# A change to a kernel

A Trainium2 kernel in Tile for eight cores. Each change is traced through the code before it is run; then its result is given, and at the end why.

## The inputs

From the reference program:

~~~python
D_MODEL = 1024
BATCH = 1
SEQ = 128
DEPTH = 1
DEC_BATCH = 1
DEC_SEQ = 512
PAST_LEN = 256
GRID_W = 64
N_HEADS = 8
HEAD_DIM = 64
V_HEAD_DIM = 2 * HEAD_DIM
Q_WIDTH = N_HEADS * 2 * HEAD_DIM
ATTN_WIDTH = N_HEADS * V_HEAD_DIM
ROPE_AXIS_DIM = HEAD_DIM // 2
ROPE_BASE = 10000.0
Q_BLOCK = 128
CHUNK = 128
GMLP_WIDTH = D_MODEL
N_GMLP_GROUPS = 8
GMLP_GROUP_DIM = GMLP_WIDTH // N_GMLP_GROUPS
N_EXPERTS = 16
EC_CAPACITY_FACTOR = 2
D_EXPERT = 2048
IN_WIDTH = 2 * Q_WIDTH + ATTN_WIDTH + 2 * GMLP_WIDTH + 2 * D_MODEL
EPS = 1e-6
kernel_name = "hybrid_diffattn_gmlp_ecmoe_prefix_step"
_drawn_inputs = setup_float32
def setup_float32(seed: int = 0) -> dict:
    key = jax.random.key(0)
    ks = jax.random.split(key, 32)
    f32 = jnp.float32
    nrm = lambda k, shape, s: jax.random.normal(k, shape, f32) * s
    D = D_MODEL
    return {
        'x_prompt': nrm(ks[0], (BATCH, SEQ, D), 1.0),
        'x_sample': nrm(ks[1], (DEC_BATCH, DEC_SEQ, D), 1.0),
        'cache_k': nrm(ks[2], (DEC_BATCH, DEPTH, PAST_LEN, N_HEADS, 2, HEAD_DIM), 1.0),
        'cache_v': nrm(ks[3], (DEC_BATCH, DEPTH, PAST_LEN, N_HEADS, V_HEAD_DIM), 1.0),
        'c': nrm(ks[4], (DEC_BATCH, D), 1.0),
        'c_ctx': nrm(ks[5], (D,), 1.0),
        'w_ada': nrm(ks[6], (DEPTH, D, 6 * D), D ** -0.5),
        'b_ada': nrm(ks[7], (DEPTH, 6 * D), 0.02),
        'norm1_g': 1.0 + nrm(ks[8], (DEPTH, D), 0.02),
        'norm2_g': 1.0 + nrm(ks[9], (DEPTH, D), 0.02),
        'w_in': nrm(ks[10], (DEPTH, D, IN_WIDTH), D ** -0.5),
        'q_norm_g': 1.0 + nrm(ks[11], (DEPTH, HEAD_DIM), 0.02),
        'k_norm_g': 1.0 + nrm(ks[12], (DEPTH, HEAD_DIM), 0.02),
        'lambda_q1': nrm(ks[13], (DEPTH, HEAD_DIM), 0.1),
        'lambda_k1': nrm(ks[14], (DEPTH, HEAD_DIM), 0.1),
        'lambda_q2': nrm(ks[15], (DEPTH, HEAD_DIM), 0.1),
        'lambda_k2': nrm(ks[16], (DEPTH, HEAD_DIM), 0.1),
        'subln_g': 1.0 + nrm(ks[17], (DEPTH, V_HEAD_DIM), 0.02),
        'gmlp_ln_g': 1.0 + nrm(ks[18], (DEPTH, GMLP_WIDTH), 0.02),
        'gmlp_ln_b': nrm(ks[19], (DEPTH, GMLP_WIDTH), 0.02),
        'w_spatial': nrm(ks[20], (DEPTH, N_GMLP_GROUPS, CHUNK, CHUNK), CHUNK ** -0.5),
        'b_spatial': 1.0 + nrm(ks[21], (DEPTH, N_GMLP_GROUPS, CHUNK), 0.02),
        'w_out': nrm(ks[22], (DEPTH, D, D), D ** -0.5),
        'w_router': nrm(ks[23], (DEPTH, D, N_EXPERTS), D ** -0.5),
        'w_gate_e': nrm(ks[24], (DEPTH, N_EXPERTS, D, D_EXPERT), D ** -0.5),
        'w_up_e': nrm(ks[25], (DEPTH, N_EXPERTS, D, D_EXPERT), D ** -0.5),
        'w_down_e': nrm(ks[26], (DEPTH, N_EXPERTS, D_EXPERT, D), D_EXPERT ** -0.5),
    }
def setup_float32(seed=0):
    import zlib
    import numpy as np
    out = dict(_drawn_inputs(seed))
    spreads = {}
    factors = {'norm1_g': 3.367,
     'norm2_g': 2.952,
     'q_norm_g': 8.0,
     'k_norm_g': 3.112,
     'lambda_q1': 4.781,
     'lambda_k1': 5.044,
     'lambda_q2': 4.768,
     'lambda_k2': 4.994,
     'subln_g': 3.882,
     'gmlp_ln_g': 5.567,
     'gmlp_ln_b': 5.296,
     'b_spatial': 4.607}
    for name, (base, spread) in spreads.items():
        noise = np.random.default_rng([zlib.crc32(name.encode()), seed]).standard_normal(out[name].shape)
        drawn = base * np.exp(spread * noise) if base else spread * noise
        out[name] = __import__('jax').numpy.asarray(drawn.astype(out[name].dtype))
    for name, factor in factors.items():
        out[name] = (out[name] * factor).astype(out[name].dtype)
    return out
def setup_inputs():
    return {k: jnp.asarray(v).astype(jnp.bfloat16) for k, v in setup_float32(0).items()}
~~~

## The kernel

This version passes the check below. Parts that the changes do not touch are left out, as marked.

~~~python
import numpy as np
import concourse.bass as bass
from concourse import mybir
BF = mybir.dt.bfloat16
F32 = mybir.dt.float32
F16 = mybir.dt.float16
ALU = mybir.AluOpType
ACT = mybir.ActivationFunctionType
AX = mybir.AxisListType.X
GROUPS = [list(range(8))]
EPS = 1e-6
KB = 1024
I32 = mybir.dt.int32
DEP = mybir.DependencyInfo(mybir.DependencyClass.Sync, mybir.DependencyReason.DATA)
# ... lines 15 to 27 left out
def _rope_tables():
    row = np.repeat(np.arange(8), 64).astype(np.float32)
    col = np.tile(np.arange(64), 8).astype(np.float32)
# ... lines 31 to 38 left out
def kernel(tc, ins, outs):
    nc = tc.nc
    V, S, P, T = nc.vector, nc.scalar, nc.gpsimd, nc.tensor
# ... lines 42 to 50 left out
    W0 = [0, 32 * KB, 64 * KB, 96 * KB, 128 * KB]
    S2, S3, S4 = W0[2], W0[3], W0[4]
    RS = 160 * KB
    from contextlib import ExitStack
    with ExitStack() as st:
        pool = st.enter_context(tc.tile_pool(name="arena", bufs=1))
        ET = mybir.EngineType
        pp = st.enter_context(tc.tile_pool(name="ps", bufs=4, space=bass.MemoryType.PSUM))
        def at(off, shape, dt, name):
            return pool.tile(shape, dt, name=name, offset=off)
        sz = {BF: 2, F16: 2, F32: 4, I32: 4}
        FLB = RS + 19 * KB + 512
        cur = {"p": RS, "f": FLB, "l": FLB + 18 * KB, "t": FLB + 18 * KB}
        lim = {"p": FLB, "f": 212480, "l": FLB + 26 * KB + 256, "t": 212480}
        def al(shape, dt, name, c="p"):
            n = int(np.prod(shape[1:])) * sz[dt]
            n = (n + 31) // 32 * 32
            o = cur[c]
            cur[c] += n
            assert cur[c] <= lim[c], (name, c, cur[c] - lim[c], cur)
            return at(o, shape, dt, name)
        def pa(shape, dt, name="pa"):
            return pp.tile(shape, dt, name=name, tag="a", bufs=4)
        def pb(shape, dt, name="pb"):
            return pp.tile(shape, dt, name=name, tag="b", bufs=2)
# ... lines 76 to 78 left out
        fifo = []
        def stream(out, in_, cost=0.1, room=3.3, after=None):
            d = nc.sync.dma_start(out=out, in_=in_)
            if after is not None:
                tc.add_manual_dep(d.ins, after.ins.name, DEP, reason="gives way to an exchange")
            left = room - cost
            for e, c in reversed(fifo):
                left -= c
                if left < 0:
                    tc.add_manual_dep(d.ins, e.ins.name, DEP, reason="bounded queue")
# ... lines 89 to 92 left out
        S.dma_start(out=crow[0:8], in_=ins["c"][0].rearrange("(k p) -> k p", p=128))
        S.dma_start(out=crow[8:16], in_=ins["c_ctx"][:].rearrange("(k p) -> k p", p=128))
        miscT = al([128, 202], F32, "miscT")
        S.dma_start(out=miscT[:], in_=misc_c[:])
# ... lines 97 to 100 left out
        S.dma_start(out=vrow[0:48], in_=ins["b_ada"][0].rearrange("(k p) -> k p", p=128))
        S.dma_start(out=vrow[48:56], in_=ins["norm1_g"][0].rearrange("(k p) -> k p", p=128))
        S.dma_start(out=vrow[56:64], in_=ins["norm2_g"][0].rearrange("(k p) -> k p", p=128))
        S.dma_start(out=vrow[64:65], in_=ins["b_spatial"][0])
        brow = al([128, 768], BF, "brow", "f")
        P.dma_start(out=brow[:, 0:64], in_=ins["q_norm_g"][:].to_broadcast([128, 64]))
        P.dma_start(out=brow[:, 64:128], in_=ins["k_norm_g"][:].to_broadcast([128, 64]))
        def late_rows():
            for i, nm in enumerate(("lambda_q1", "lambda_q2", "lambda_k1", "lambda_k2")):
                P.dma_start(out=brow[:, 128 + 64 * i:192 + 64 * i], in_=ins[nm][:].to_broadcast([128, 64]))
# ... lines 111 to 116 stand in the diff
        ada_src = ins["w_ada"][0].rearrange("(k p) n -> p k n", p=128)
        x = [at(S2 + (12 + 2 * g) * KB, [128, 1024], BF, f"x{g}") for g in range(5)]
        for g in range(4):
            stream(x[g][:], ins["x_sample"][0][g * 128:(g + 1) * 128, :], 0.8, 99)
        stream(wada[:], ada_src[:, :, bass.ds(pid * 256, 256)], 1.6, 99)
# ... lines 122 to 139 left out
        stream(vaug[:, 0:2, 0:128], ins["cache_v"][0, 0].rearrange("(t p) h d -> p t (h d)", p=128), 0.36, 5)
        wada2 = at(S2 + 4 * KB, [128, 8, 512], BF, "wada2")
        for i in range(4):
            stream(wada2[:, 2 * i:2 * i + 2], ada_src[:, 2 * i:2 * i + 2, bass.ds(pid * 512 + 2048, 512)], 0.8, 4)
        wr = al([128, 8, 16], BF, "wr", "f")
# ... lines 145 to 158 stand in the diff
                    for c in range(2):
                        stream(t[c][:], src[k * 128:(k + 1) * 128, c * 1024:(c + 1) * 1024], 0.8, after=after)
                ts.append(t)
        wo = at(S4 + 8 * KB, [128, 8, 1024], BF, "wo")
# ... lines 163 to 171 stand in the diff
            ag(dst, src, "R (g i) f -> S (R i) g f", sizes={"i": 16})
        nrt = {}
        def rsqrt(*a, **k):
            for f in rsqrt_steps(*a, **k):
                f()
        def rsqrt_steps(out, in_, scale, name, c="f"):
            sh = list(in_.shape)
            w = al([128] + [int(np.prod(sh[1:]))], F32, "rw" + name, c)[0:sh[0]]
            y = al([128] + [int(np.prod(sh[1:]))], F32, "ry" + name, c)[0:sh[0]]
            z = al([128] + [int(np.prod(sh[1:]))], F32, "rz" + name, c)[0:sh[0]]
            if len(sh) == 3:
                w, y, z = (a.rearrange("p (a b) -> p a b", b=sh[2]) for a in (w, y, z))
            steps = [
                lambda: V.tensor_scalar(w, in_, scale, EPS, ALU.mult, ALU.add),
                lambda: V.tensor_scalar(y.bitcast(I32), w.bitcast(I32), 1, None, ALU.logical_shift_right),
                lambda: V.tensor_scalar(y.bitcast(I32), y.bitcast(I32), -1.0, float(0x5F3759DF), ALU.mult, ALU.add),
            ]
            for dst in (y, out):
                steps += [
                    lambda: V.tensor_tensor(z, y, y, ALU.mult),
                    lambda: V.scalar_tensor_tensor(z, z, -0.5, w, ALU.mult, ALU.mult),
# ... lines 193 to 198 stand in the diff
        cs = al([16, 128], F32, "cs", "f")
        act(ce[:], crow[:], ACT.Tanh, scale=0.5)
        V.scalar_tensor_tensor(cs[:], ce[:], 1.0, crow[:], ALU.add, ALU.mult)
# ... lines 202 to 207 left out
        def ada(w, nb, name):
            ps = pa([128, nb, 2], F32)
            for b in range(nb):
                for k in range(8):
                    T.matmul(ps[:, b, :], lhsT=w[:, k, b * 128:(b + 1) * 128], rhs=condT[:, :, k], start=(k == 0), stop=(k == 7))
            loc = al([128, nb * 2], F32, name + "l", "f")
            act(loc[:], ps[:].rearrange("p a b -> p (a b)"), ACT.Copy)
            allv = al([128, 8, nb * 2], F32, name + "g", "f")
            ag(allv[:], loc[:], "R p f -> S p R f")
            return allv[:].rearrange("p r (b c) -> p (r b) c", c=2)
        hT = at(S3, [128, 8, 640], F16, "hT")
# ... lines 219 to 232 left out
        dg = [at(S3 + (14 * KB + 256 * g), [128, 128], F16, f"dg{g}") for g in range(5)]
# ... lines 234 to 241 left out
        for k in range(8):
            if k < 4:
                ph = pa([128, 512], F32)[:]
            elif k % 2 == 0:
                pbt = pb([128, 2, 512], F32)
                ph = pbt[:, 0]
            else:
                ph = pbt[:, 1]
# ... lines 250 to 252 left out
        m1 = al([128, 16, 2], F32, "m1", "f")
# ... lines 254 to 276 left out
        subg = al([128, 128], F32, "subg", "f")
# ... lines 278 to 287 stand in the diff
            for k in range(max(len(q) for q in seqs)):
                for q in seqs:
                    if k < len(q):
                        q[k]()
        kv = al([128, 2, 128], BF, "kv")
# ... lines 293 to 303 stand in the diff
            sq = pool.tile([128, 256], F32, name=f"sq{t % 2}", offset=S3 + 10 * KB + (t % 2) * KB)
            act(raw[t][:], pq[:].rearrange("p (a s d) -> p a s d", a=3, s=2), ACT.Copy)
            act(sq[:], pq[:, 0:256], ACT.Square)
            st1[t] = sq
            P.tensor_copy(vaug[:, 2 + t, 0:128], raw[t][:, 2].rearrange("p s d -> p (s d)"))
        def qkv_mm(t):
            pq = pa([128, 384], F32)
            for k in range(8):
                T.matmul(pq[:], lhsT=hT[:, k, t * 128:(t + 1) * 128], rhs=winq[:, k, :], start=(k == 0), stop=(k == 7))
            qkv_out(t, pq)
# ... lines 314 to 319 left out
        def qkv_sum(t):
            V.tensor_reduce(s4[:, 0, t, :], st1[t][:].rearrange("p (a b) -> p a b", a=4), AX, ALU.add)
# ... lines 322 to 346 left out
        def qkv_tr(t):
            qk = st1[t, "qk"]
            pk = pb([64, 4, 128], F16)
            for a in range(2):
                for s in range(2):
                    T.transpose(pk[:, a * 2 + s, :], qk[:, a, s, :], identh[:])
            if t == 4:
                V.tensor_copy(qTp[0:64], pk[:, 0:2, :])
# ... lines 355 to 370 stand in the diff
            act(junk[:], gz[:, t, :], ACT.Square, accum_out=gst[:, t, 1:2])
        lsum = al([128, 2], F32, "lsum", "f")
        nlam = al([128, 1], F32, "nlam")
        sq_v(ssx[:, 4:5], x[4][:], sqj[1][:])
# ... lines 375 to 381 stand in the diff
        rsq = rsqrt_steps(s4[:, 1, 0:4, :], s4[:, 0, 0:4, :], 1.0 / 64, "q0")
        zipped(rsq, [lambda: None, lambda: qkv_add(0), lambda: None, lambda: qkv_add(1), lambda: None, lambda: qkv_add(2), lambda: None, lambda: qkv_add(3)])
# ... lines 384 to 386 left out
        pk = pb([64, 4, 128], BF)
# ... lines 388 to 392 left out
        gates(1)
        pws = pa([128, 128], BF)
        T.transpose(pws[:], wsp[:], identb[:])
        wspT = al([128, 128], BF, "wspT", "f")
# ... lines 397 to 404 stand in the diff
        bo = al([65, 128], BF, "bo", "f")
# ... lines 406 to 411 left out
        load("g", 0)
# ... lines 413 to 425 stand in the diff
        def put_max(t):
            qt, kt_, q0, nk = qk_of(t)
            pm = pa([128, 128], F16)
            T.transpose(pm[64:66, :], mxs[:, t, :], identh[:])
            V.tensor_copy(qt[64:66, :, q0:q0 + 128], bcast(pm[64:66, :].unsqueeze(1), [2, 2, 128]))
        def probs(t, *fill):
            fill = [f for g in fill for f in g]
            qt, kt_, q0, nk = qk_of(t)
            PT = pool.tile([128, 2 * nk, 128], F16, name=f"PT{t}", offset=S3 + (10 + 3 * t) * KB if t < 4 else S3 + 29 * KB + 512)
            ch = [(s, j) for s in range(2) for j in range(nk)]
            for c0 in range(0, 2 * nk, 4):
                c1 = min(2 * nk, c0 + 4)
# ... lines 438 to 455 stand in the diff
            if nk == 1:
                return [lambda: (piece(0, [0]), piece(1, [0]))]
# ... lines 458 to 464 stand in the diff
            def b():
                po = st1[t, "po"]
                if on_act:
                    V.tensor_tensor(rl[:, 1:2], rl[:, 1:2], nlam[:], ALU.mult)
                    act(u[:], po[:, 1, 0:128], ACT.Copy, scale=rl[:, 1:2])
                else:
                    V.tensor_scalar(u[:], po[:, 1, 0:128], rl[:, 1:2], nlam[:], ALU.mult, ALU.mult)
            def c():
                po = st1[t, "po"]
                V.scalar_tensor_tensor(oN[:, t, :], po[:, 0, 0:128], rl[:, 0:1], u[:], ALU.mult, ALU.add)
            def d():
                if on_act:
                    act(u[:], oN[:, t, :], ACT.Square, accum_out=so[:, 0, col[t]:col[t] + 1])
                else:
                    V.scalar_tensor_tensor(u[:], oN[:, t, :], 1.0, oN[:, t, :], ALU.mult, ALU.mult, accum_out=so[:, 0, col[t]:col[t] + 1])
            return [a, b, c, d]
        col = {0: 0, 1: 1, 4: 2, 2: 3, 3: 4}
# ... lines 482 to 515 stand in the diff
            P.tensor_tensor(gu[:, t, :], gu[:, t, :], tb[:], ALU.mult)
            P.tensor_scalar(tb[:], tg[:, t, 0:128], 1.0, None, ALU.add)
            P.tensor_tensor(ta[:, t, :], tb[:], subg[:], ALU.mult)
# ... lines 519 to 521 left out
        def behind(inst, k=0):
            tc.add_manual_dep(inst.ins, gate_inst[k].ins.name, DEP, reason="after the exchange")
# ... lines 524 to 528 left out
        lnorm = [
            lambda: gate_inst.append(V.tensor_reduce(gs[:].rearrange("p a b -> p (a b)"), gsa[:].rearrange("p r f -> p f r"), AX, ALU.add)),
            lambda: V.tensor_scalar(gs[:], gs[:], 1.0 / 1024, None, ALU.mult),
            lambda: V.tensor_tensor(mu2[:], gs[:, :, 0], gs[:, :, 0], ALU.mult),
            lambda: V.tensor_tensor(mu2[:], gs[:, :, 1], mu2[:], ALU.subtract),
# ... lines 534 to 581 stand in the diff
        P.tensor_tensor(m2[:, 16:24, :], m2[:, 16:24, :], bcast(vT[:, 56:64].unsqueeze(2), [128, 8, 2]), ALU.mult)
        P.tensor_scalar(m2[:, 0:8, :], m2[:, 0:8, :], 64.0, None, ALU.mult)
        g1x = al([128, 8, 80], F32, "g1x")
        shh = al([128, 8, 80], F16, "shh", "f")
# ... lines 586 to 598 left out
        P.affine_select(out=tie[:], in_=tie[:], pattern=[[1, 896]], compare_op=ALU.is_ge, fill=-1e-37, base=-384, channel_multiplier=-1)
# ... lines 600 to 615 left out
        x1all = at(FLB, [128, 5, 1024], F16, "x1all")
        affa = al([128, 5, 17], F32, "affa")
        aff = al([80, 17], F32, "aff", "t")
        pht = pb([80, 2, 1024], F16)
        w_first = []
        def out_cols(a, b):
            pm = pa([128, 4, 80], F32)
# ... lines 623 to 631 left out
        with tc.collective(replica_groups=GROUPS, shared_outs=[x1all[:], affa[:]], sems=2) as cc:
            def send(h):
                hs = slice(512 * h, 512 * h + 512)
                act(x1t[:, hs], pht[:, h, 0:512], ACT.Copy)
                return cc.remote_dma_broadcast_einops(x1all[:, :, hs], x1t[:, hs], remote_sem=cc.sems[0], sizes={"i": 16}, repeat="R (g i) f -> S (R i) g f")
# ... lines 637 to 643 left out
            for c, (a, b) in enumerate(((0, 64), (64, 80))):
                for k in range(8):
                    T.matmul(plg[a:b, 0:32], lhsT=x1h[:, k, a:b], rhs=wrh[:, c, k].rearrange("p h e -> p (h e)"), start=(k == 0), stop=(k == 7))
            pss = pa([80, 1], F32)
            for k in range(8):
# ... lines 649 to 656 stand in the diff
            V.scalar_tensor_tensor(lg[:], plg[:, 16:32], aff[:, 16:17], lg[:], ALU.mult, ALU.add)
# ... lines 658 to 664 stand in the diff
        a2x = at(FLB + 13 * KB, [128, 8, 80], F16, "a2x")
        shx = at(FLB + 14 * KB + 256, [128, 8, 80], F16, "shx")
        spread(a2x, 16)
        spread(shx, 8)
# ... lines 669 to 676 stand in the diff
        Sl = al([128, 5, 2, 64], F16, "Sl")
        xe = al([128, 8, 2, 80], F16, "xe")
        rkh = al([128, 5, 2], F16, "rkh")
        rkr = at(FLB + 5 * KB + 512, [16, 2, 640], F16, "rkr")
# ... lines 681 to 692 left out
        def gather_steps(e):
            pe = []
            def mm(gs):
                for g in gs:
                    for k in range(8):
                        ph = pe[k // 4][:, k % 4, :]
# ... lines 699 to 722 left out
            rank_of(0, prr, g)
# ... lines 724 to 732 stand in the diff
        def slot_gates():
            rr = al([128, 5], F32, "rr", "l")
            rh = al([128, 5], F16, "rh", "l")
# ... lines 736 to 761 left out
        def gate_up(e, between={}):
            hid = al([128, 16, 80], BF, "hid0", "l") if e == 0 else at(S2, [128, 16, 80], BF, "hid1")
# ... lines 764 to 777 left out
        def down(e, hid, between=None, send=None):
            w = wt["d", e]
            EO = S2 + 3 * KB if e else FLB
            ye = at(EO + KB + 256, [80, 8, 2, 64], BF, f"ye{e}") if e == 0 else at(EO + KB + 256, [80, 2, 8, 64], BF, f"ye{e}")
# ... lines 782 to 793 stand in the diff
                pt = ptb[:, 1 if i else 0, a * 128:b * 128]
                for d in range(a, b):
                    T.transpose(pt[:, (d - a) * 128:(d - a + 1) * 128], yT[i][:, d - a, :], identb[:])
                pt = pt.rearrange("p (a b) -> p a b", b=64)
                s0, s1 = a % 4 * 2, a % 4 * 2 + 2 * (b - a)
                dst = ye[:, s0:s1, a // 4, :] if e == 0 else ye[:, a // 4, s0:s1, :]
                if i:
                    V.tensor_scalar(dst, pt, gate[:, e:e + 1], None, ALU.mult)
                else:
# ... lines 803 to 824 stand in the diff
        cur["l"] += 2560
# ... lines 826 to 835 left out
        hid = gate_up(0, pieces(13, [(0, gm[0]), (1, gm[1]), (1, gm[2]), (1, gm[3]), (9, gd[1]), (2, gd[2])]))
# ... lines 837 to 839 left out
        Sall = at(W0[1], [128, 5, 2, 512], BF, "Sall")
        def one_hots(g):
            n = slice(0, 512) if g < 4 else slice(512, 640)
            V.tensor_scalar(Sall[:, g, :, 0:n.stop - n.start], rka[:, :, n], slot16[:, g:g + 1], None, ALU.is_equal)
        trs0, ship0 = down(0, hid)
        yea0 = []
        def rest():
# ... lines 847 to 870 stand in the diff
        with tc.collective(replica_groups=GROUPS, shared_outs=[t[:] for t in yea1 + fina], sems=4) as cc:
            incs = []
            def send(h, ye):
                incs.append(cc.remote_dma_broadcast_einops(yea1[h][:], ye[:, h], remote_sem=cc.sems[h], sizes={"i": 16}, rearrange="R (g i) S f -> S (R i) g f"))
# ... lines 875 to 887 stand in the diff
            for h in range(2):
                cc.wait_inc(cc.sems[2 + h], incs[2 + h], acquire=[fina[h][:]])
        for h in range(2):
            cs = slice(512 * h, 512 * h + 512)
# ... lines 892 to 894 left out
~~~

## The check

Each version is built for the chip and then run in the instruction-level simulator with its race detector on. The run must end, and the outputs must be finite and agree with the reference within bounds. A version can fail by a data race, a semaphore race, a deadlock, NaN or inf, wrong values, a read of memory that it has not written, or a refusal by the build. The simulator fills memory that was never written with NaN and refuses most reads of bytes that still belong to an earlier tile. Tile gives a tile its slot at its first write; tiles of one tag take their slots in the order in which the code first writes them, while other ready work may be reordered; a deadlock over slots is found when the kernel is built.

## Change 1, to the kernel above

~~~diff
--- before.py
+++ after.py
@@ -111,6 +111,12 @@
             P.dma_start(out=brow[:, 384:512], in_=ins["subln_g"][:].to_broadcast([128, 128]))
             P.dma_start(out=brow[:, 512:640], in_=ins["gmlp_ln_g"][:].to_broadcast([128, 128]))
             P.dma_start(out=brow[:, 640:768], in_=ins["gmlp_ln_b"][:].to_broadcast([128, 128]))
+        qTa = al([128, 2, 512], F16, "qTa", "f")
+        kTa = al([128, 2, 768], F16, "kTa")
+        qTp = al([128, 2, 128], F16, "qTp", "f")
+        kTp = al([128, 2, 128], F16, "kTp", "f")
+        for m in (qTa, kTa, qTp, kTp):
+            P.memset(m[64:128], 0.0)
         pid = nc.sync.partition_id()
         sy = nc.sync.dma_start
         wada = at(S2, [128, 8, 256], BF, "wada1")
@@ -145,14 +151,14 @@
         stream(wr[:], ins["w_router"][0].rearrange("(k p) e -> p k e", p=128), 0.45, 4)
         slots = {("g", 0): 0, ("u", 0): 1, ("d", 0): 2, ("g", 1): 3, ("u", 1): 4, ("d", 1): 0}
         wt = {}
-        def load(nm, e, lo=0, hi=8, after=None):
+        def load(nm, e, lo=0, hi=8, after=None, cs=(0, 1)):
             src = {"g": ins["w_gate_e"], "u": ins["w_up_e"], "d": ins["w_down_e"]}[nm][0, e]
             ts = wt.setdefault((nm, e), [])
             for k in range(lo, hi):
                 o = W0[slots[nm, e]] + k * 4 * KB
                 if nm == "d":
-                    t = at(o, [128, 2, 1024], BF, f"w{nm}{e}{k}")
-                    for c in range(2):
+                    t = at(o, [128, 2, 1024], BF, f"w{nm}{e}{k}") if 0 in cs else ts.pop()
+                    for c in cs:
                         stream(t[:, c], src[k * 256 + c * 128:k * 256 + c * 128 + 128, :], 0.8, after=after)
                 else:
                     t = [at(W0[slots[nm, e]] + (c * 8 + k) * 2 * KB, [128, 1024], BF, f"w{nm}{e}{k}{c}") for c in range(2)]
@@ -163,9 +169,12 @@
         def load_wo():
             for i in range(8):
                 stream(wo[:, i, :], ins["w_out"][0].rearrange("(k p) n -> p k n", p=128)[:, i, :], 0.8)
-        def ag(dst, src, pattern, kind="repeat", sizes=None):
+        def ag(dst, src, pattern, kind="repeat", sizes=None, after=None):
             with tc.collective(replica_groups=GROUPS, shared_outs=[dst], sems=1) as cc:
                 (r,) = cc.sems
+                if after is not None:
+                    hold = P.memset(held[:], 0.0)
+                    tc.add_manual_dep(hold.ins, after.ins.name, DEP, reason="gives way to the loads")
                 inc = cc.remote_dma_broadcast_einops(dst, src, remote_sem=r, sizes=sizes, **{kind: pattern})
                 cc.wait_inc(r, inc, acquire=[dst])
         def ag_tok(dst, src):
@@ -193,6 +202,21 @@
                     lambda dst=dst: V.scalar_tensor_tensor(dst, z, 1.5, y, ALU.add, ALU.mult),
                 ]
             return steps
+        def rsqrt1_steps(out, in_, scale, name, c="f"):
+            n = in_.shape[0]
+            w, y, z, v = (al([128, 1], F32, a + name, c)[0:n] for a in ("rw", "ry", "rz", "rv"))
+            steps = [
+                lambda: V.tensor_scalar(w, in_, scale, EPS, ALU.mult, ALU.add),
+                lambda: V.tensor_scalar(y.bitcast(I32), w.bitcast(I32), 1, None, ALU.logical_shift_right),
+                lambda: (V.tensor_scalar(y.bitcast(I32), y.bitcast(I32), -1.0, float(0x5F3759DF), ALU.mult, ALU.add), V.tensor_scalar(v, w, 0.5, None, ALU.mult)),
+            ]
+            for dst in (y, out):
+                steps += [
+                    lambda: V.scalar_tensor_tensor(z, y, y, v, ALU.mult, ALU.mult),
+                    lambda dst=dst: V.scalar_tensor_tensor(dst, z, 1.5, y, ALU.subtract, ALU.mult),
+                ]
+            return steps
+        held = al([1, 8], F32, "held")
         identh = al([128, 128], F16, "identh")
         identb = al([128, 128], BF, "identb")
         ce = al([16, 128], F32, "ce", "f")
@@ -278,10 +302,6 @@
         P.tensor_scalar(subg[:], brow[:, 384:512], 0.8 * 0.5 / 64, None, ALU.mult)
         ln4 = al([128, 2, 64], F32, "ln4", "f")
         P.tensor_tensor(ln4[:], brow[:, 128:256].rearrange("p (a b) -> p a b", a=2), brow[:, 256:384].rearrange("p (a b) -> p a b", a=2), ALU.mult)
-        qTa = al([66, 2, 512], F16, "qTa", "f")
-        kTa = al([66, 2, 768], F16, "kTa")
-        qTp = al([66, 2, 128], F16, "qTp", "f")
-        kTp = al([66, 2, 128], F16, "kTp", "f")
         P.tensor_copy(kTa[64:66], bcast(miscT[64:66, 193:195].unsqueeze(2), [2, 2, 768]))
         P.tensor_copy(kTp[64:66], bcast(miscT[64:66, 193:195].unsqueeze(2), [2, 2, 128]))
         def zipped(*seqs):
@@ -293,11 +313,11 @@
         C1O = S2 + 12 * KB
         st1 = {}
         def prompt_h():
-            ph = pb([128, 8, 128], F32)
+            phs = [pa([128, 4, 128], F32) for _ in range(2)]
             for k in range(8):
-                T.matmul(ph[:, k, :], lhsT=x[4][:, k * 128:(k + 1) * 128], rhs=dg[4][:], start=True, stop=True)
+                T.matmul(phs[k // 4][:, k % 4, :], lhsT=x[4][:, k * 128:(k + 1) * 128], rhs=dg[4][:], start=True, stop=True)
             for k in range(8):
-                act(hT[:, k, 512:640], ph[:, k, :], ACT.Identity, scale=m1[:, 8 + k, 1:2], bias=m1[:, k, 1:2])
+                act(hT[:, k, 512:640], phs[k // 4][:, k % 4, :], ACT.Identity, scale=m1[:, 8 + k, 1:2], bias=m1[:, k, 1:2])
         s4 = al([128, 2, 5, 4], F32, "s4", "f")
         raw = [at(S4 + 8 * KB + 1536 * t, [128, 3, 2, 64], F32, f"raw{t}") for t in range(5)]
         def qkv_out(t, pq):
@@ -355,16 +375,18 @@
                 act(kTp[0:64], pk[:, 2:4, :], ACT.Copy)
             else:
                 V.tensor_copy(qTa[0:64, :, t * 128:(t + 1) * 128], pk[:, 0:2, :])
-                act(kTa[0:64, :, 256 + t * 128:384 + t * 128], pk[:, 2:4, :], ACT.Copy)
+                V.tensor_copy(kTa[0:64, :, 256 + t * 128:384 + t * 128], pk[:, 2:4, :])
         gz = at(S4 + 24 * KB, [128, 5, 128], F32, "gz")
         gu = at(S4 + 24 * KB + 2560, [128, 5, 128], F32, "gu")
         tg = at(S4 + 24 * KB + 5120, [128, 5, 256], F16, "tg")
         gst = al([128, 5, 2], F32, "gst", "f")
         junk = at(S3 + 29 * KB, [128, 128], F32, "junk")
-        def gates(t):
+        def gates(t, middle=None):
             pg = pa([128, 512], F32)
             for k in range(8):
                 T.matmul(pg[:], lhsT=hT[:, k, t * 128:(t + 1) * 128], rhs=wing[:, k, :], start=(k == 0), stop=(k == 7))
+                if k == 3 and middle:
+                    middle()
             act(gz[:, t, :], pg[:, 0:128], ACT.Gelu_apprx_tanh, accum_out=gst[:, t, 0:1])
             act(gu[:, t, :], pg[:, 128:256], ACT.Gelu_apprx_tanh)
             act(tg[:, t, :], pg[:, 256:512], ACT.Tanh, scale=0.5)
@@ -375,7 +397,6 @@
         rsqrt(rsx[:, 4:5], ssx[:, 4:5], 1.0 / 1024, "x4")
         V.tensor_scalar(dg[4][:], identh[:], rsx[:, 4:5], None, ALU.mult)
         qkv_mm4()
-        prompt_h()
         for t in range(4):
             qkv_sum(t)
             qkv_rope(t)
@@ -397,8 +418,7 @@
         act(wspT[:], pws[:], ACT.Copy)
         for t in range(4):
             qkv_tr(t)
-        qkv_mm(4)
-        qkv_sum(4)
+        prompt_h()
         prs = pa([1, 128], F32)
         T.matmul(prs[:], lhsT=onesb[:], rhs=wspT[:], start=True, stop=True)
         wb = al([65, 128], F16, "wb", "f")
@@ -413,13 +433,13 @@
         oN = al([128, 5, 128], F32, "oN", "f")
         so = al([128, 2, 5], F32, "so", "f")
         mxs = al([128, 5, 2], F16, "mxs", "f")
-        def smax(t):
+        def smax(t, ss=(0, 1)):
             qt, kt_, q0, nk = (qTa, kTa, t * 128, 768) if t < 4 else (qTp, kTp, 0, 128)
-            for s in range(2):
+            for s in ss:
                 ps = pb([128, 768], F32)
                 for c0 in range(0, nk, 512):
                     c1 = min(nk, c0 + 512)
-                    T.matmul(ps[:, c0:c1], lhsT=qt[0:64, s, q0:q0 + 128], rhs=kt_[0:64, s, c0:c1], start=True, stop=True)
+                    T.matmul(ps[:, c0:c1], lhsT=qt[:, s, q0:q0 + 128], rhs=kt_[:, s, c0:c1], start=True, stop=True)
                 V.tensor_reduce(mxs[:, t, s:s + 1], ps[:, 0:nk], AX, ALU.max, negate=True)
         def qk_of(t):
             return (qTa, kTa, t * 128, 6) if t < 4 else (qTp, kTp, 0, 1)
@@ -438,18 +458,21 @@
                 ps = pa([128, 4, 128], F32)
                 for c in range(c0, c1):
                     s, j = ch[c]
-                    T.matmul(ps[:, c - c0, :], lhsT=kt_[0:66, s, j * 128:(j + 1) * 128], rhs=qt[0:66, s, q0:q0 + 128], start=True, stop=True)
+                    T.matmul(ps[:, c - c0, :], lhsT=kt_[:, s, j * 128:(j + 1) * 128], rhs=qt[:, s, q0:q0 + 128], start=True, stop=True)
                 act(PT[:, c0:c1, :], ps[:, 0:c1 - c0, :], ACT.Exp)
                 n = -(-len(fill) * 4 // (2 * nk - c0)) if c0 + 4 < 2 * nk else len(fill)
                 for f in fill[:n]:
                     f()
                 del fill[:n]
             st1[t, "PT"] = PT
+        pair = {4: 0}
         def pv(t):
             nk, v0 = (6, 0) if t < 4 else (1, 6)
             def piece(s, js):
                 if s == 0 and js[0] == 0:
-                    st1[t, "po"] = pb([128, 2, 129], F32)
+                    if ("pair", pair.get(t, t)) not in st1:
+                        st1["pair", pair.get(t, t)] = pb([128, 2, 512], F32)
+                    st1[t, "po"] = st1["pair", pair.get(t, t)][:, int(t == 4), 0:258].rearrange("p (s f) -> p s f", s=2)
                 po, PT = st1[t, "po"], st1[t, "PT"]
                 for j in js:
                     T.matmul(po[:, s, :], lhsT=PT[:, s * nk + j, :], rhs=vaug[:, v0 + j, 0:129], start=(j == 0), stop=(j == nk - 1))
@@ -458,7 +481,7 @@
             return [lambda s=s, js=js: piece(s, js) for s in range(2) for js in ((0, 1, 2), (3, 4, 5))]
         def pv_scale(t, on_act=False):
             rl = al([128, 2], F32, f"rl{t}", "f")
-            u = pool.tile([128, 128], F32, name=f"u{t % 2}", offset=S3 + 30 * KB + (t % 2) * 512)
+            u = pool.tile([128, 128], F32, name=f"u{t}", offset=S3 + 25 * KB + t * 512)
             def a():
                 po = st1[t, "po"]
                 V.reciprocal(rl[:], po[:, :, 128])
@@ -482,34 +505,43 @@
         ta = at(S4 + 24 * KB + 0, [128, 5, 128], F32, "ta") if False else al([128, 5, 128], F32, "ta", "f")
         TBO = cur["f"]
         cur["f"] += KB
+        nothing = lambda: None
         smax(0)
-        for f in rsqrt_steps(s4[:, 1, 4:5, :], s4[:, 0, 4:5, :], 1.0 / 64, "q4"):
-            f()
+        gates(2, lambda: smax(1, [0]))
+        smax(1, [1])
+        qkv_mm(4)
+        smax(2, [0])
+        qkv_sum(4)
+        rsp = rsqrt_steps(s4[:, 1, 4:5, :], s4[:, 0, 4:5, :], 1.0 / 64, "q4")
+        def middle():
+            smax(2, [1])
+            zipped(rsp[3:5])
+            put_max(0)
+            zipped(rsp[5:6])
+        zipped(rsp[:3])
+        gates(3, middle)
+        smax(3, [0])
+        zipped(rsp[6:])
         qkv_norm(4)
-        gates(2)
-        smax(1)
-        put_max(0)
-        gates(3)
-        V.tensor_reduce(lsum[:], ln4[:], AX, ALU.add)
-        gates(4)
-        smax(2)
-        put_max(1)
-        qkv_tr(4)
-        smax(3)
-        put_max(2)
-        smax(4)
+        gates(4, lambda: smax(3, [1]))
         gsa = al([128, 8, 10], F32, "gsa", "f")
         ag(gsa[:], gst[:].rearrange("p a b -> p (a b)"), "R p f -> S p R f")
+        qkv_tr(4)
+        ad2 = ada(wada2, 4, "ad2")
+        put_max(1)
+        smax(4)
+        V.tensor_reduce(lsum[:], ln4[:], AX, ALU.add)
         act(lsum[:], lsum[:], ACT.Exp)
+        put_max(2)
         V.tensor_tensor(nlam[:], lsum[:, 1:2], lsum[:, 0:1], ALU.subtract)
         V.tensor_scalar_add(nlam[:], nlam[:], -0.2)
+        put_max(3)
         probs(0)
-        ad2 = ada(wada2, 4, "ad2")
-        put_max(3)
         put_max(4)
         load("u", 0)
         load_wo()
-        load("d", 0)
+        load("d", 0, 0, 7)
+        load("d", 0, 7, 8, cs=(0,))
         def scaled_gates(t):
             tb = pool.tile([128, 128], F32, name=f"tb{t % 2}", offset=TBO + (t % 2) * 512)
             first = P.tensor_scalar(tb[:], tg[:, t, 128:256], 1.0, 0.5 / 64, ALU.add, ALU.mult)
@@ -534,48 +566,55 @@
             lambda: V.tensor_scalar(mu2[:], mu2[:], 0.0, None, ALU.max),
         ] + rsqrt_steps(rln[:], mu2[:], 1.0, "ln")
         mT = al([128, 8, 5, 16], F16, "mT")
-        def gmlp():
+        def gmlp_mm():
             for a, b in ((0, 4), (4, 5)):
-                psp = pa([128, 4, 128], F32)
+                psp = st1["psp", a] = pa([128, 4, 128], F32)
                 for t in range(a, b):
                     T.matmul(psp[:, t - a, :], lhsT=wspT[:], rhs=zn[t][:], start=True, stop=False)
                     T.matmul(psp[:, t - a, :], lhsT=wb[:], rhs=bo[:], start=False, stop=True)
-                V.tensor_tensor(gu[:, a:b], psp[:, 0:b - a], gu[:, a:b], ALU.mult)
-        def merge(t):
-            mg = pool.tile([128, 128], F16, name=f"mg{t % 2}", offset=S3 + 29 * KB + (t % 2) * 256)
-            V.scalar_tensor_tensor(oN[:, t, :], oN[:, t, :], so[:, 1, col[t]:col[t] + 1], ta[:, t, :], ALU.mult, ALU.mult)
-            V.tensor_tensor(mg[:], gu[:, t, :], oN[:, t, :], ALU.add)
+        def gmlp_v(a, b):
+            V.tensor_tensor(gu[:, a:b], st1["psp", a][:, 0:b - a], gu[:, a:b], ALU.mult)
+        def gate_o(t, eng):
+            eng.tensor_tensor(oN[:, t, :], oN[:, t, :], ta[:, t, :], ALU.mult)
+        def merge_v(t):
+            mg = pool.tile([128, 128], F16, name=f"mg{t}", offset=S3 + 27 * KB + 512 + t * 256)
+            V.scalar_tensor_tensor(mg[:], oN[:, t, :], so[:, 1, col[t]:col[t] + 1], gu[:, t, :], ALU.mult, ALU.add)
+            st1[t, "mg"] = mg
+        def merge_t(t):
             pm = pa([128, 128], F16)
-            T.transpose(pm[:], mg[:], identh[:])
+            T.transpose(pm[:], st1[t, "mg"][:], identh[:])
             act(mT[:, :, t, :], pm[:].rearrange("p (s i) -> p s i", s=8), ACT.Copy)
-        for f in lnorm:
+        for f in lnorm[:10]:
             f()
         behind(scaled_gates(4))
-        for t in range(5):
+        def znorm(t):
             V.tensor_scalar(zn[t][:], gz[:, t, :], gs[:, t, 0:1], rln[:, t:t + 1], ALU.subtract, ALU.mult)
             gate_inst.append(P.tensor_tensor(zn[t][:], zn[t][:], brow[:, 512:640], ALU.mult))
-        probs(1, pv(0))
         probs(4)
-        zipped(pv_scale(0))
+        probs(1, pv(4), pv(0))
+        zipped(lnorm[10:], pv_scale(4), pv_scale(0))
+        gate_o(0, P)
+        gate_o(4, P)
         probs(2, pv(1))
-        zipped(pv_scale(1))
-        gmlp()
-        probs(3, pv(4), pv(2))
-        zipped(pv_scale(4))
+        p1 = pv_scale(1)
+        zipped([p1[0], p1[1], nothing, p1[2], nothing, p1[3]], [lambda t=t: znorm(t) for t in range(5)])
+        gate_o(1, P)
         rsa = rsqrt_steps(so[:, 1, 0:3], so[:, 0, 0:3], 1.0 / 128, "o")
+        probs(3, pv(2))
         for f in pv(3):
             f()
-        p2, p3 = pv_scale(2, True), pv_scale(3)
-        zipped(rsa[:6], p2[:2])
-        p2[2]()
-        zipped(rsa[6:], p3[:3])
-        p3[3]()
-        p2[3]()
-        rsb = rsqrt_steps(so[:, 1, 3:5], so[:, 0, 3:5], 1.0 / 128, "o2")
-        merge(0)
-        zipped(rsb, [lambda: None, lambda: merge(1), lambda: None, lambda: None, lambda: merge(4)])
-        merge(2)
-        merge(3)
+        gmlp_mm()
+        p2, p3 = pv_scale(2), pv_scale(3)
+        zipped(rsa, [p2[0], nothing, p2[1], nothing, p2[2], nothing, p2[3], nothing, p3[0]])
+        rs2 = rsqrt1_steps(so[:, 1, 3:4], so[:, 0, 3:4], 1.0 / 128, "o2")
+        rs3 = rsqrt1_steps(so[:, 1, 4:5], so[:, 0, 4:5], 1.0 / 128, "o3")
+        zipped(rs2, [p3[1], lambda: gmlp_v(0, 4), p3[2], lambda: gmlp_v(4, 5), p3[3], lambda: gate_o(2, V)])
+        zipped(rs3, [lambda: merge_v(0), nothing, lambda: merge_v(1), lambda: gate_o(3, V), lambda: merge_v(4), lambda: merge_v(2)])
+        for t in (0, 1, 4):
+            merge_t(t)
+        merge_t(2)
+        merge_v(3)
+        merge_t(3)
         m2 = al([128, 32, 2], F32, "m2")
         behind(P.tensor_tensor(m2[:], ad2, bcast(vT[:, 16:48].unsqueeze(2), [128, 32, 2]), ALU.add), 5)
         P.tensor_scalar(m2[:, 16:24, :], m2[:, 16:24, :], 1.0, None, ALU.add)
@@ -649,8 +688,8 @@
                 T.matmul(pss[:], lhsT=sqx[:, k, :], rhs=onesb[:], start=(k == 0), stop=(k == 7))
             tok_major(6, 8)
             inc += send(1)
-            load("g", 1, 0, 2, w_first[0])
-            rsqrt(aff[:, 16:17], pss[:], 1.0 / 1024, "h2", "t")
+            for f in rsqrt1_steps(aff[:, 16:17], pss[:], 1.0 / 1024, "h2", "t"):
+                f()
             lg = al([80, 16], F32, "lg", "t")
             lm = al([80, 3], F32, "lm", "t")
             V.scalar_tensor_tensor(lg[:], plg[:, 0:16], aff[:, 16:17], lbias[:], ALU.mult, ALU.add)
@@ -658,7 +697,7 @@
             V.tensor_reduce(lm[:, 0:1], lg[:], AX, ALU.max, negate=True)
             act(aff[:, 0:16], lg[:], ACT.Exp, bias=lm[:, 0:1], accum_out=lm[:, 1:2])
             V.reciprocal(lm[:, 2:3], lm[:, 1:2])
-            V.tensor_scalar(aff[:, 0:16], aff[:, 0:16], lm[:, 2:3], None, ALU.mult)
+            got = V.tensor_scalar(aff[:, 0:16], aff[:, 0:16], lm[:, 2:3], None, ALU.mult)
             inc_a = cc.remote_dma_broadcast_einops(affa[:], aff[:], remote_sem=cc.sems[1], sizes={"i": 16}, repeat="R (g i) f -> S (R i) g f")
             cc.wait_inc(cc.sems[1], inc_a, acquire=[affa[:]])
             cc.wait_inc(cc.sems[0], inc, acquire=[x1all[:]])
@@ -669,8 +708,9 @@
         pidv = nc.vector.partition_id()
         pidp = nc.gpsimd.partition_id()
         affo = al([128, 5, 2], F32, "affo")
-        got = V.tensor_copy(affo[:], affa[:, :, bass.ds(pidv * 2, 2)])
-        load("g", 1, 2, 8, got)
+        V.tensor_copy(affo[:], affa[:, :, bass.ds(pidv * 2, 2)])
+        load("d", 0, 7, 8, got, cs=(1,))
+        load("g", 1, 0, 8, got)
         load("u", 1)
         rank = al([128, 5, 2], F32, "rank")
         jk = at(FLB + 12 * KB, [128, 512], BF, "jk")
@@ -724,9 +764,9 @@
         prr = rank_rows(1)
         for fn in gather_steps(0):
             fn()
-        x1s = at(FLB + 26 * KB + 256, [128, 5, 2, 64], F16, "x1s")
+        x1s = at(FLB + 26 * KB + 256, [128, 2, 5, 64], F16, "x1s")
         for h in range(2):
-            P.tensor_copy(x1s[:, :, h, :], x1all[:, :, bass.ds(pidp * 64 + 512 * h, 64)])
+            P.tensor_copy(x1s[:, h], x1all[:, :, bass.ds(pidp * 64 + 512 * h, 64)])
         g2x = al([128, 8, 80], F32, "g2x", "l")
         spread(g2x, 24)
         gate = al([80, 2], F32, "gate")
@@ -782,12 +822,17 @@
             ptb = pb([80, 2, 1024], BF)
             parts = ((0, 4), (4, 5), (5, 7), (7, 8))
             yT = [at(EO + 160 * a, [128, b - a, 80], BF, f"yT{e}{a}") for a, b in parts]
-            def mms(i):
+            pys = {}
+            def mms(i, fs):
                 a, b = parts[i]
-                py = pa([128, 4, 80], F32)
-                for d, f0 in [(d, f0) for f0 in ((0, 12) if i == 0 else (0,)) for d in range(a, b)]:
-                    for f in range(f0, (f0 + 12 if f0 == 0 else 16) if i == 0 else 16):
-                        T.matmul(py[:, d - a, :], lhsT=w[f // 2][:, f % 2, d * 128:(d + 1) * 128], rhs=hid[:, f, :], start=(f == 0 and (i > 0 or d == 0)), stop=(f == 15 and (i > 0 or d == 3)))
+                if i not in pys:
+                    pys[i] = pa([128, 4, 80], F32)
+                py = pys[i]
+                for d in range(a, b):
+                    for f in range(*fs):
+                        T.matmul(py[:, d - a, :], lhsT=w[f // 2][:, f % 2, d * 128:(d + 1) * 128], rhs=hid[:, f, :], start=(f == 0 and d == a), stop=(f == 15 and d == b - 1))
+                if fs[1] < 16:
+                    return
                 V.tensor_tensor(yT[i][:], py[:, 0:b - a], g2x[:, a:b], ALU.mult)
             def tr(i):
                 a, b = parts[i]
@@ -803,22 +848,24 @@
                     act(dst, pt, ACT.Copy, scale=gate[:, e:e + 1])
             if e == 0:
                 for i in range(4):
-                    mms(i)
+                    mms(i, (0, 12))
+                    mms(i, (12, 16))
                 def ship():
                     yea = at(EO + 3 * KB + 256, [128, 5, 128], BF, f"yea{e}")
                     ag(yea[:], ye[:].rearrange("p s h f -> p s (h f)"), "R (g i) S f -> S (R i) g f", "rearrange", sizes={"i": 16})
                     return yea
                 return [lambda i=i: tr(i) for i in range(4)], ship
-            mms(0)
-            mms(1)
+            mms(0, (0, 12))
+            mms(0, (12, 16))
+            mms(1, (0, 16))
             tr(0)
             send(0, ye)
-            mms(2)
+            mms(2, (0, 16))
             tr(1)
-            mms(3)
+            between(0)
+            mms(3, (0, 16))
             tr(2)
-            if between:
-                between()
+            between(1)
             tr(3)
             send(1, ye)
         SGO = cur["l"]
@@ -847,24 +894,24 @@
             trs0[3]()
             yea0.append(ship0())
         oh = [(4, lambda g=g: one_hots(g)) for g in range(5)]
-        def comb_mm(po, e, yea, gset):
-            for tg in gset:
-                if tg < 4:
-                    for g in range(4):
-                        T.matmul(po[:, tg, :], lhsT=Sall[:, g, e, tg * 128:(tg + 1) * 128], rhs=yea[:, g, :], start=(g == 0), stop=(g == 3))
-                else:
-                    T.matmul(po[:, tg, :], lhsT=Sall[:, 4, e, 0:128], rhs=yea[:, 4, :], start=True, stop=True)
+        def comb_mm(po, e, yea):
+            for tg in range(5):
+                for g in range(4) if tg < 4 else (4,):
+                    sl = Sall[:, g, e, tg * 128:(tg + 1) * 128] if tg < 4 else Sall[:, 4, e, 0:128]
+                    T.matmul(po[:, tg, :], lhsT=sl, rhs=yea[:, g, :], start=False, stop=(e == 1 and tg == 4))
         hid = gate_up(1, pieces(0, [(0, trs0[0]), (1, trs0[1]), (1, trs0[2]), (1, rest)] + oh))
         yea0 = yea0[0]
         kvall = at(W0[1] + 24 * KB, [128, 2, 8, 128], BF, "kvall")
-        ag(kvall[:], kv[:], "R p c f -> S p c R f")
+        ag(kvall[:], kv[:], "R p c f -> S p c R f", after=fifo[-4][0])
         sy(out=outs[2][0, 0].rearrange("n h s d -> n (h s d)"), in_=kvall[:, 0].rearrange("p h d -> p (h d)"))
         sy(out=outs[3][0, 0].rearrange("n h d -> n (h d)"), in_=kvall[:, 1].rearrange("p h d -> p (h d)"))
         po0 = []
-        def fill():
-            po0.append(pb([128, 5, 128], F32))
-            comb_mm(po0[0], 0, yea0, [0, 1])
-        fin0 = at(W0[1] + 20 * KB, [128, 5, 2, 64], F32, "fin0")
+        def before(h):
+            if not h:
+                pbt = pb([128, 2, 512], F32)
+                po0.extend(pbt[:, i, 0:320].rearrange("p (g f) -> p g f", g=5) for i in range(2))
+            T.matmul(po0[h], lhsT=identh[:], rhs=x1s[:, h], start=True, stop=False)
+            comb_mm(po0[h], 0, yea0[:, :, 64 * h:64 * h + 64])
         fin = at(W0[1] + 22 * KB + 512, [128, 2, 5, 64], BF, "fin")
         fina = [at(S2 + (12 + 5 * h) * KB, [128, 5, 8, 64], BF, f"fina{h}") for h in range(2)]
         yea1 = [at(S2 + 6 * KB + 256 + 640 * h, [128, 5, 64], BF, f"yea1{h}") for h in range(2)]
@@ -875,13 +922,13 @@
                 if h == 0:
                     cc.wait_inc(cc.sems[0], incs[0], acquire=[yea1[0][:]])
             def finish(h):
-                po = pa([128, 5, 64], F32)
-                comb_mm(po, 1, yea1[h], range(5))
-                V.tensor_tensor(fin[:, h], po[:], fin0[:, :, h, :], ALU.add)
+                comb_mm(po0[h], 1, yea1[h])
+                if h:
+                    V.tensor_copy(fin[:, h], po0[h])
+                else:
+                    act(fin[:, h], po0[h], ACT.Copy)
                 incs.append(cc.remote_dma_broadcast_einops(fina[h][:], fin[:, h], remote_sem=cc.sems[2 + h], repeat="R p g f -> S p g R f"))
-            down(1, hid, fill, send)
-            comb_mm(po0[0], 0, yea0, [2, 3, 4])
-            V.tensor_tensor(fin0[:], po0[0][:].rearrange("p g (h f) -> p g h f", h=2), x1s[:], ALU.add)
+            down(1, hid, before, send)
             finish(0)
             cc.wait_inc(cc.sems[1], incs[1], acquire=[yea1[1][:]])
             finish(1)
~~~

### Trace

1. The hunks in order.
- qTa, kTa, qTp, kTp move up, grow from 66 to 128 partitions, rows 64:128 memset on Pool.
- `load` gains `cs`; `ag` gains `after` with a Pool memset of `held`.
- `rsqrt1_steps` is new.
- `prompt_h` uses two "a" tiles instead of one "b" tile and runs later; one kTa copy moves to Vector; `gates` gains `middle`.
- `smax` and `probs` contract over 128 rows; `pv` pairs tiles 4 and 0; `u` moves.
- Softmax, gating and merge are reordered.
- Loads of d0 and g1 hang on a new `got`.
- x1s is transposed to [128,2,5,64]; `mms` takes an f range; the combine accumulates x1s and both experts in PSUM.

2. Does the wider contraction read unwritten or wrong rows? `P.memset(m[64:128], 0.0)` fills rows 64..127 over all columns, then `P.tensor_copy(kTa[64:66], ...)` overwrites two rows. `qkv_tr` and the cache transposes fill rows 0:64. In `smax(t)` the qt rows 64:66 must still be zero. Tile 0: both smax halves precede put_max(0) in `middle`. Tile 2: s=0 precedes gates(3), s=1 is first in `middle`, put_max(2) is later. Tile 3: s=0, then s=1 inside gates(4), then put_max(3). Tile 4: smax(4) precedes put_max(4). Each put_max writes only its own 128 columns. `probs` then adds rows 66..127 as zero times zero. Values agree.

3. Slices of the q4 chain: `rsp` has 3+6=9 steps, run as [:3], [3:5], [5:6], [6:]. All nine run in order, after qkv_sum(4) and before qkv_norm(4).

4. Does moving `prompt_h` lose a producer or source? It writes hT columns 512:640; the first readers, qkv_mm(4) and gates(4), now follow it. Two [128,4,128] F32 tiles are one bank each. Its sources are x[4] at S2+20..22 KB and dg[4] at S3+15 KB. The rope tiles that may lie at `C1O` are in left-out lines, so their extent cannot be checked. The same holds for winq, now read by qkv_mm(4) after `load("g", 0)`. No printed line puts another tile on those bytes.

5. Can "a"/"b" slots cycle? Inside gates(3) pg is open while `middle` takes one two-bank "b" tile and one "a" tile for pm; pm is evacuated by Vector with no dependence on pg. Each smax tile is freed by its own reduce. The open pg group has its own bank, so another `start` does not clear its bits; the Trainium skill's PSUM page limits clearing to the output's bank and quadrants.

6. Pairing: pv(4) runs first and creates `("pair", 0)`, taking `[:, 1, 0:258]`; pv(0) finds it and takes `[:, 0, 0:258]`. Each is 1032 bytes in its own 2 KiB bank. Within one, s=0 ends before s=1 starts, so the second start clears bits only over finished data. Fill in probs(1): five functions over c0=0,4,8 give 2, 2, 1. "b" sequence: pair, t1, t2, t3. The pair's last reads, in both pv_scale c steps, precede pv(2); t1's precede pv(3). Two slots suffice.

7. New `u` bytes: S3+25 KB to 27.5 KB; mg 27.5 to 28.75 KB; junk begins at 29, PT4 at 29.5, PT3 ends at 22. No printed tile that is in use at that time collides.

8. `lnorm` has 5+9=14 entries: [:10], then the last four beside pv_scale(4) and pv_scale(0). znorm follows with rln complete, appending gate_inst[1..5]; `behind(..., 5)` comes later, so index 5 exists. gmlp_mm follows all five znorm calls.

9. Does gating spoil the norm? `gate_o` multiplies oN by ta in place, and d must read oN first. Tiles 0 and 4: d in the preceding zipped. Tile 1: p1[3] before `gate_o(1, P)`. Tile 2: p2[3] in the rsa zip, gate_o(2) last in the rs2 list. Tile 3: p3[3] in rs2's zip, gate_o(3) in rs3's. so columns 0:3 (tiles 0,1,4) are filled before rsa, 3 before rs2, 4 before rs3. gmlp_v precedes every merge_v; merge_v(3) follows rs3. The product is the old one reassociated.

10. Sign in `rsqrt1_steps`: z = y·y·w/2, then (z−1.5)·y, which is the negative of Newton's result. The second pass squares away the sign in z and multiplies by the negative y, returning a positive value. The pointer scalar y has n partitions; for "h2" n=80, matching pss. Growth is 160 bytes in "f", 32 in "p", 32 in "t"; full totals cannot be formed.

11. Split d0: the first call appends seven tiles, the second appends k=7 with c=0 only, the third pops that tile, streams c=1 and puts it back. Both halves precede down(0). `got` is the affinity scaling, an earlier instruction. No cycle.

12. `held`: is Pool stuck? The memset waits for `fifo[-4][0]`, an earlier stream whose printed waits are local bounded-queue and slot releases. Nothing before it needs the kv exchange, and `held` has its own bytes.

13. `mms`: for i=2, d=5 f=0 starts and clears the bank, so d=6 f=0 overwrites. For i=0, all four d run f 0..11 after one start, then 12..15; Vector reads only when fs ends at 16. Matches the old form.

14. Combine: pbt gives two 320-column views, one per bank. The x1s matmul with identh starts the bank and writes all 320 columns on 128 partitions; each comb_mm with start=False then adds. Expert 0 uses yea0 columns 64h..64h+63, matching `(h f)`; expert 1 uses yea1[h]. Final stop is e=1, tg=4, as `mms` closed four regions with one stop. yea1[0] is acquired in send(0), yea1[1] before finish(1). incs stay 0..3. ptb plus pbt are two "b" slots.

15. Is the PSUM sum right in value? The F16 identity reproduces x1s exactly in fp32; bf16 products join it. `act` and Vector read different banks into disjoint fin halves.

16. No fault follows from the printed lines. Riskiest is the combine without start; `T.matmul(po0[h], lhsT=identh[:], rhs=x1s[:, h], start=True, stop=False)` closes it by setting every bit first. Left-out lines that bear on x[4] and winq are the remaining doubt. A pass is forecast.

Verdict before the run: it passes the check (chance of passing: 77 in 100).

### Result

The version passed the check.

## Why change 1 passed

A near version deadlocked:

~~~text
concourse.bass_interp.DeadlockException: Deadlock detected!
Tile pb_1001 (needed by I-1002, InstMatmult from kernel.py::460) is waiting for a slot of tag 'b' of pool 'ps' (bufs=2); all of that tag's slots are held by pb_897, pb_959.
Tile u0_927 (needed by I-933, InstTensorScalarPtr from kernel.py::476) is waiting for a slot of tag 'offset=129024 bytes=512 bufs=1 align_bytes=32' of pool 'arena' (bufs=1); all of that tag's slots are held by u0_925.
If the tiles on a line above must be live at the same time, raise bufs= for their tag or give some of them another tag.
[cut]
~~~

From that version to this one (the hunks that bear on the fault; 15 others are left out):

~~~diff
--- before.py
+++ after.py
@@ -464,5 +482,5 @@
         def pv_scale(t, on_act=False):
             rl = al([128, 2], F32, f"rl{t}", "f")
-            u = pool.tile([128, 128], F32, name=f"u{t % 2}", offset=S3 + 30 * KB + (t % 2) * 512)
+            u = pool.tile([128, 128], F32, name=f"u{t}", offset=S3 + 25 * KB + t * 512)
             def a():
                 po = st1[t, "po"]
@@ -575,10 +594,9 @@
         probs(1, pv(4), pv(0))
         zipped(lnorm[10:], pv_scale(4), pv_scale(0))
-        for t in range(5):
-            znorm(t)
         gate_o(0, P)
         gate_o(4, P)
         probs(2, pv(1))
-        zipped(pv_scale(1))
+        p1 = pv_scale(1)
+        zipped([p1[0], p1[1], nothing, p1[2], nothing, p1[3]], [lambda t=t: znorm(t) for t in range(5)])
         gate_o(1, P)
         rsa = rsqrt_steps(so[:, 1, 0:3], so[:, 0, 0:3], 1.0 / 128, "o")
~~~

The most fragile place is `zipped(lnorm[10:], pv_scale(4), pv_scale(0))`. It takes one step of each list per round, so the b step of tile 4 writes its `u`, and the b step of tile 0 writes its own `u` before tile 4's c and d have run. Both `u` tiles are live at once. `name=f"u{t}", offset=S3 + 25 * KB + t * 512` gives them separate bytes, S3+27 KB and S3+25 KB.

In the near version `t % 2` is 0 for both. `S3 + 30 * KB` is 98304 + 30720 = 129024, the offset in the message. `u0_927`, needed by I-933 (likely tile 0's b), waits for `u0_925` (likely tile 4's). That tile is released only after its c and d, which the code puts behind I-933 on Vector. The wait for 'b' is likely a consequence: `pb_897` (the pair) and `pb_959` (tile 1) cannot be drained, so `pb_1001` (pv(2)) gets no slot. That two live tiles cannot share one slot comes from the message.

The earlier kernel also used `t % 2`, but ran `zipped(pv_scale(0))` and `zipped(pv_scale(4))` apart and paired `p2` with `p3`, which differ in parity. The deadlock was found at build, so nothing reached a chip.

The trace in hindsight. The forecast was right. One sentence is false as written: step 4's "No printed line puts another tile on those bytes". The d0 weight tile k=5 (S2+20 to 24 KB) lies on x[4], and PT1 (S3+13 to 16 KB) lies on dg[4]. Both are first written after `prompt_h`, so the forecast does not suffer. Step 7 decided it only in part: it recounted the `u` bytes correctly (25 to 27.5 KB) but asked only whether other tiles collide, not whether two `u` tiles must live together. Step 6's "Two slots suffice" holds only because the pair gets drained, and that rests on the separate `u` bytes. Step 16 ranked the combine as riskiest; the near run points to `u`. Step 4 (x[4], winq) and step 12 (the contents of `fifo`) rested on left-out lines. The pass settles those doubts for the simulator, as well as the combine in steps 14 and 15; it settles nothing about the chip.

To carry over. When two step lists that each hold a scratch tile are interleaved on one engine, check that their scratch offsets differ for exactly the paired indices; a `t % 2` slot that served them one after the other can deadlock at build.
